# A change to a kernel

A Trainium2 kernel in Tile. Each change is traced through the code before it is run; then its result is given, and at the end why.

## The inputs

From the reference program:

~~~python
D_MODEL = 1024
BATCH = 1
SEQ = 512
DEPTH = 2
N_A_LAYERS = DEPTH // 2
N_B_LAYERS = DEPTH - N_A_LAYERS
SSM_GROUP = 16
SSM_GROUPS = D_MODEL // SSM_GROUP
SSM_STATE = 64
DT_MIN = 1e-3
DT_MAX = 1e-1
HEAD_DIM = 64
N_HEADS = D_MODEL // HEAD_DIM
DILATED_BRANCHES = ((128, 1), (512, 4), (2048, 16))
N_BRANCHES = len(DILATED_BRANCHES)
BRANCH_WIDTH = N_HEADS * HEAD_DIM
Q_WIDTH = N_BRANCHES * BRANCH_WIDTH
D_FF = 4 * D_MODEL
BLOCK = 128
EPS = 1e-6
NEG = -1e30
kernel_name = "yoco_s5_dilated_attn_hybrid"
_drawn_inputs = setup_inputs
def setup_inputs(seed: int = 0) -> dict:
    key = jax.random.key(seed)
    ks = jax.random.split(key, 24)
    f32 = jnp.float32
    def nrm(k, shape, std):
        return jax.random.normal(k, shape, f32) * std
    n_idx = jnp.arange(SSM_STATE, dtype=f32)
    gp = (N_A_LAYERS, SSM_GROUPS, SSM_STATE)
    return {
        "x": nrm(ks[0], (BATCH, SEQ, D_MODEL), 1.0),
        "c": nrm(ks[1], (BATCH, D_MODEL), 1.0),
        "ln_g": 1.0 + nrm(ks[2], (DEPTH, 2, D_MODEL), 0.02),
        "ada_w": nrm(ks[3], (DEPTH, 2, D_MODEL, 3 * D_MODEL), 0.5 * D_MODEL ** -0.5),
        "ada_b": nrm(ks[4], (DEPTH, 2, 3 * D_MODEL), 0.02),
        "ssm_lam_re": -0.5 + nrm(ks[5], gp, 0.01),
        "ssm_lam_im": math.pi * n_idx + nrm(ks[6], gp, 0.01),
        "ssm_log_dt": jax.random.uniform(ks[7], (N_A_LAYERS, SSM_GROUPS), f32, math.log(DT_MIN), math.log(DT_MAX)),
        "ssm_b_re": nrm(ks[8], gp + (SSM_GROUP,), (2 * SSM_GROUP) ** -0.5),
        "ssm_b_im": nrm(ks[9], gp + (SSM_GROUP,), (2 * SSM_GROUP) ** -0.5),
        "ssm_c_re": nrm(ks[10], (N_A_LAYERS, SSM_GROUPS, SSM_GROUP, SSM_STATE), 0.5),
        "ssm_c_im": nrm(ks[11], (N_A_LAYERS, SSM_GROUPS, SSM_GROUP, SSM_STATE), 0.5),
        "ssm_d": nrm(ks[12], (N_A_LAYERS, D_MODEL), 1.0),
        "ssm_w_glu": nrm(ks[13], (N_A_LAYERS, D_MODEL, 2 * D_MODEL), D_MODEL ** -0.5),
        "kv_g": 1.0 + nrm(ks[14], (D_MODEL,), 0.02),
        "kv_ada_w": nrm(ks[15], (D_MODEL, 2 * D_MODEL), 0.5 * D_MODEL ** -0.5),
        "kv_ada_b": nrm(ks[16], (2 * D_MODEL,), 0.02),
        "w_kv": nrm(ks[17], (D_MODEL, 2 * Q_WIDTH), D_MODEL ** -0.5),
        "attn_w_q": nrm(ks[18], (N_B_LAYERS, D_MODEL, Q_WIDTH), D_MODEL ** -0.5),
        "attn_w_o": nrm(ks[19], (N_B_LAYERS, BRANCH_WIDTH, D_MODEL), BRANCH_WIDTH ** -0.5),
        "mlp_w1": nrm(ks[20], (DEPTH, D_MODEL, D_FF), D_MODEL ** -0.5),
        "mlp_w2": nrm(ks[21], (DEPTH, D_FF, D_MODEL), D_FF ** -0.5),
        "final_g": 1.0 + nrm(ks[22], (D_MODEL,), 0.02),
    }
def setup_inputs(seed=0):
    import zlib
    import numpy as np
    out = dict(_drawn_inputs(seed))
    spreads = {}
    factors = {'ln_g': 4.254, 'ssm_lam_re': 8.0, 'kv_g': 8.0, 'kv_ada_b': 8.0, 'final_g': 2.835}
    for name, (base, spread) in spreads.items():
        noise = np.random.default_rng([zlib.crc32(name.encode()), seed]).standard_normal(out[name].shape)
        drawn = base * np.exp(spread * noise) if base else spread * noise
        out[name] = __import__('jax').numpy.asarray(drawn.astype(out[name].dtype))
    for name, factor in factors.items():
        out[name] = (out[name] * factor).astype(out[name].dtype)
    return out
~~~

## The kernel

This version passes the check below. Parts that the changes do not touch are left out, as marked.

~~~python
import math
from contextlib import ExitStack, contextmanager
import concourse.bass as bass
import concourse.tile as tile
from concourse import mybir
from concourse._compat import with_exitstack
F32 = mybir.dt.float32
F32R = mybir.dt.float32r
AF = mybir.ActivationFunctionType
ALU = mybir.AluOpType
P = 128
D = 1024
KT = D // P
T = 512
FF = 4 * D
L = 8
NC = T // L
GI = 32
EPS = 1e-6
MAGIC = 1.5 * 2.0 ** 23
TWO_PI_1 = 6.28125
TWO_PI_2 = 0.0019350051879882812
TWO_PI_3 = 2.0 * math.pi - TWO_PI_1 - TWO_PI_2
NEG = -1e30
C_ID = 0
C_ONE = 128
C_SWAP = 256
C_DK = 384
C_SG = 416
C_REP = 418
C_MSK = 546
C_BLK = 562
C_MOD = 566
C_N = 598
HALF = [slice(0, T // 2), slice(T // 2, T)]
M_W = [64 * (qb + 1) + (256 if qb else 128) for qb in range(4)]
# ... lines 37 to 69 left out
class Trunk:
    def __init__(self, ctx, tc, a, out):
        self.tc, self.nc, self.a, self.out = tc, tc.nc, a, out
        self.dbg = {}
        self.sb = ctx.enter_context(tc.tile_pool(name="sb", bufs=1))
        self.ps = ctx.enter_context(tc.tile_pool(name="ps", bufs=1, space=bass.MemoryType.PSUM))
        self.dram = ctx.enter_context(tc.tile_pool(name="dr", bufs=1, space=bass.MemoryType.DRAM))
        self.n = 0
    def t(self, shape, tag, bufs=1, dt=F32):
        self.n += 1
        return self.sb.tile(shape, dt, name=f"{tag}_{self.n}", tag=tag, bufs=bufs)
    def w(self, shape, dt=F32):
        return self.t(shape, "W", 13, dt)
    def hid(self, shape, dt=F32):
        return self.t(shape, "hid", 4, dt)
    def mm_ps(self):
        self.n += 1
        return self.ps.tile([P, 512], F32, name=f"mm{self.n}", tag="mm", bufs=4)
    def aux_ps(self):
        self.n += 1
        return self.ps.tile([P, 512], F32, name=f"aux{self.n}", tag="aux", bufs=4)
# ... lines 91 to 127 left out
    def vectors(self):
        nc = self.nc
        self.vec = {}
        for gi, (grp, n, nat) in enumerate(self.vec_rows):
            pt = self.aux_ps()
            nc.tensor.transpose(pt[:, 0:n], nat, self.ident[0:n, 0:n])
            col = self.t([P, n], f"vcol{gi}")
            nc.scalar.copy(col, pt[:, 0:n])
            o = 0
            for name, _, m in grp:
                self.vec[name] = col[:, o:o + m]
                o += m
    def load_x(self):
        nc, a = self.nc, self.a
        xn = [self.hid([P, 4, 512]) for _ in range(2)]
        xv = a["x"][0].rearrange("(c i l) (s f) -> i s c l f", i=2, l=4, s=2)
        for i in range(2):
            for s in range(2):
                nc.sync.dma_start(xn[i][s * 64:(s + 1) * 64], xv[i, s])
        self.x_nat = xn
        self.h = [self.t([P, T], f"h{k}") for k in range(KT)]
    def norm_x(self):
        nc = self.nc
        xn = self.x_nat
        ss = self.t([P, L], "ss")
        junk = self.t([P, 512], "sqs")
        for l in range(L):
            nc.scalar.activation(junk, xn[l // 4][:, l % 4], AF.Square, accum_out=ss[:, l:l + 1])
        pt = self.aux_ps()
        nc.tensor.matmul(pt[:, 0:L], self.swap, ss, start=True, stop=True)
        self.rs = self.t([P, L], "rs")
        nc.scalar.activation(self.rs, pt[:, 0:L], AF.Sqrt, bias=self.eps, scale=1.0 / D)
        self.xg = [self.w([P, 16, L, 16]) for _ in range(2)]
    def scale_x(self, hf):
        for l in range(L):
            self.nc.scalar.activation(self.xg[hf][:, :, l], self.x_nat[l // 4][:, l % 4, hf * 256:(hf + 1) * 256]
                                      .rearrange("p (g c) -> p g c", c=16), AF.Identity, scale=self.rs[:, l:l + 1])
    def transpose_x(self, fts):
        nc = self.nc
        for ft in fts:
            for hb in range(2):
                pt = self.mm_ps().rearrange("p (r s c) -> p r s c", r=4, s=2)
                for r in range(4):
                    nc.tensor.transpose(pt[:, r], self.x_nat[hb][:, r, ft * P:(ft + 1) * P], self.ident)
                for s in range(2):
                    hv = self.h[ft + 4 * s].rearrange("p (c l) -> p l c", l=L)
                    nc.scalar.copy(hv[:, hb * 4:hb * 4 + 4], pt[:, :, s, :])
    def skip(self):
        nc = self.nc
        pt = self.aux_ps()
        nc.tensor.transpose(pt[0:32, 0:64], self.dn.rearrange("g e c -> g (e c)"), self.ident[0:64, 0:64])
        self.dT = self.t([32, 64], "dT")
        nc.scalar.copy(self.dT, pt[0:32, 0:64])
# ... lines 181 to 193 left out
    def ada_load(self, fts):
# ... lines 195 to 208 left out
        return tiles
    def ada_dot(self, pa, tiles, ks):
        nc = self.nc
        n = tiles[0].shape[-1]
        for k in ks:
            for j in range(4):
                nc.tensor.matmul(pa[j * 32:(j + 1) * 32, 0:n], self.cb[:, k], tiles[k][:, j // 2, j % 2],
                                 start=(k == 0), stop=(k == KT - 1), tile_position=(0, j * 32))
# ... lines 217 to 240 left out
        def finish():
            nc.vector.tensor_copy(m.rearrange("p i f s g -> p (i f s g)"), pm[:, 0:ng * 6])
            nc.vector.scalar_tensor_tensor(m[:, 1], m[:, 1], 1.0, m[:, 2], ALU.add, ALU.mult)
        return finish
    def ssm_in_tr(self, ft):
        nc = self.nc
        self.unit[ft] = self.unit[ft] or {}
        self.unit[ft]["ups"] = []
        xg = self.xg[ft // 2]
        for hb in range(2):
            pt = self.mm_ps().rearrange("p (g x) -> p g x", g=4)
            for j in range(4):
                g = ft % 2 * 8 + hb * 4 + j
                nc.tensor.transpose(pt[:, j], xg[:, g].rearrange("p l c -> p (l c)"), self.ident)
            self.unit[ft]["ups"].append(pt)
    def ssm_in(self, ft):
        nc = self.nc
        u = self.unit[ft]
        ut = u["uu"][:, 0]
        for hb, pt in enumerate(u["ups"]):
            sh, g = [self.mod[ft][:, i, :, hb * 4:hb * 4 + 4].rearrange("p s g -> p g s")
                     .unsqueeze(3).broadcast_to([P, 4, 2, NC]) for i in range(2)]
            uv = ut[:, hb * 4:hb * 4 + 4].rearrange("p g (s c) -> p g s c", s=2)
            nc.vector.tensor_tensor(uv, pt.rearrange("p g (s c) -> p g s c", s=2), g, ALU.mult)
            nc.vector.tensor_tensor(uv, uv, sh, ALU.add)
    def cmul(self, eng, outr, outi, ar, ai, br, bi, t1, t2):
        eng.tensor_tensor(outr, ar, br, ALU.mult)
        eng.tensor_tensor(t1, ai, bi, ALU.mult)
        eng.tensor_tensor(outi, ar, bi, ALU.mult)
        eng.tensor_tensor(t2, ai, br, ALU.mult)
        eng.tensor_tensor(outr, outr, t1, ALU.subtract)
        eng.tensor_tensor(outi, outi, t2, ALU.add)
    def pinned(self, *only):
        @contextmanager
        def cm():
            start = len(self.nc.cur_bb.bb.instructions)
            yield
            last = {}
            nc = self.nc
            engines = [e.engine for e in only or (nc.tensor, nc.scalar, nc.vector, nc.gpsimd)]
            for i in self.nc.cur_bb.bb.instructions[start:]:
                if i.engine not in engines:
                    continue
                if i.engine in last:
                    self.after(i, last[i.engine])
                last[i.engine] = i
        return cm()
    def ssm_params(self):
        nc, a = self.nc, self.a
        v = nc.vector
        G = 64
# ... lines 292 to 320 left out
        def two(y):
            return y.unsqueeze(1).broadcast_to([G, 2, G])
# ... lines 323 to 355 left out
        for vw, o, sgn in ((bn.rearrange("g i (n c) -> g c (i n)", c=16), bc[0], ((1, 1), (-1, 1))),
                           (cn.rearrange("g c i n -> g c (i n)"), bc[1], ((1, -1), (1, 1)))):
            for hb in range(2):
# ... lines 359 to 362 left out
                for j in range(2):
# ... lines 364 to 367 left out
                    for i in range(2):
                        od, pd = ov[i * 64:i * 64 + 64], pv[(i ^ j) * 64:(i ^ j) * 64 + 64]
                        if sgn[j][i] == 1:
                            nc.scalar.copy(od, pd)
                        else:
                            nc.scalar.mul(od, pd, -1.0)
        self.dn = dn
        self.q, self.qx = q, qx
    def ssm_powers(self):
# ... lines 377 to 379 left out
        G = 64
# ... lines 381 to 393 left out
        for s in range(2):
            rows = slice(s * 64, s * 64 + 64)
            v.tensor_copy(rq[rows], pt[rows, 2:5, s * GI:(s + 1) * GI])
        self.r8 = rq[:, 2]
# ... lines 398 to 400 left out
        while n < 8:
            br = pwr[:, n - 1:n].broadcast_to([P, n, G])
            bi = pwi[:, n - 1:n].broadcast_to([P, n, G])
            lo, hi = slice(8 - 2 * n, 8 - n), slice(8 - n, 8)
            self.cmul(pool, pcr[:, lo], pci[:, lo], pcr[:, hi], pci[:, hi], br, bi, t3[:, 0:n], t4[:, 0:n])
            m = min(n, 7 - n)
# ... lines 407 to 422 left out
        def grow(n, o, m):
            br = er[:, :, n:n + 1].broadcast_to([P, GI, m])
            bi = ei[:, :, n:n + 1].broadcast_to([P, GI, m])
            a, b = slice(o, o + m), slice(n + o, n + o + m)
            self.cmul(v, er[:, :, b], ei[:, :, b], er[:, :, a], ei[:, :, a], br, bi, ew[:, 0, :, 0:m], ew[:, 1, :, 0:m])
        for n in (1, 2, 4, 8):
# ... lines 429 to 433 left out
    def pw4(self, i, ft, s, n):
        g = s * GI + ft * 8
        return self.pw[i][:, 0:n, g:g + 8].rearrange("p l g -> p g l").unsqueeze(3).broadcast_to([P, 8, n, 16])
    def ch4(self, x, i, ft, s, n):
        g = s * GI + ft * 8
        return x[:, i, g:g + 8].unsqueeze(2).broadcast_to([P, 8, n, 16])
    def ssm_p_tiles(self, ft):
        u = self.unit[ft] = self.unit[ft] or {}
        u["pp"] = self.w([P, 16, 8, 16])
        u["pT"] = self.w([P, 16, P])
        u["zs"] = self.w([P, 4, 8, NC])
        u["uu"] = (self.w if ft < 2 else self.hid)([P, 2, 8, P])
    def ssm_p(self, ft, s, eng):
        u = self.unit[ft]
        pp = u["pp"][:, s * 8:s * 8 + 8]
        tp = u["zs"][:, 2 * s:2 * s + 2].rearrange("p i g c -> p (i g c)").rearrange("p (g l c) -> p g l c", g=8, c=16)
        eng.tensor_tensor(pp, self.pw4(2, ft, s, 8), self.ch4(self.bT, 0, ft, s, 8), ALU.mult)
        eng.tensor_tensor(tp, self.pw4(3, ft, s, 8), self.ch4(self.bT, 1, ft, s, 8), ALU.mult)
        eng.tensor_tensor(pp, pp, tp, ALU.add)
    def ssm_p_tr(self, ft, s):
        nc = self.nc
        u = self.unit[ft]
        for hb in (2 * s, 2 * s + 1):
            pt = self.aux_ps().rearrange("p (g x) -> p g x", g=4)
            for j in range(4):
                nc.tensor.transpose(pt[:, j], u["pp"][:, hb * 4 + j].rearrange("p l c -> p (l c)"), self.ident)
            nc.scalar.copy(u["pT"][:, hb * 4:hb * 4 + 4], pt)
    def ssm_q(self, ft, eng):
        nc = self.nc
# ... lines 463 to 466 left out
        for s in range(2):
            g = s * GI + ft * 8
            g8 = slice(s * 8, s * 8 + 8)
            b8 = bz[:, 0:512].rearrange("p (g x) -> p g x", x=32)[:, g8, 16:32]
            tb = fl[:, 896:1024].rearrange("p (g c) -> p g c", c=16)
            c0 = [self.pw[4 + i][:, g:g + 8].unsqueeze(2).broadcast_to([P, 8, 16]) for i in range(2)]
            eng.tensor_tensor(b8, c0[0], self.bT[:, 0, g:g + 8], ALU.mult)
            eng.tensor_tensor(tb, c0[1], self.bT[:, 1, g:g + 8], ALU.mult)
            eng.tensor_tensor(b8, b8, tb, ALU.add)
            nc.scalar.copy(q[:, g8, 0], self.cT[:, 0, g:g + 8])
            qs = q[:, g8, 1:8]
            tq = fl[:, 0:896].rearrange("p (g l c) -> p g l c", g=8, c=16)
            eng.tensor_tensor(qs, self.pw4(0, ft, s, 7), self.ch4(self.cT, 0, ft, s, 7), ALU.mult)
            eng.tensor_tensor(tq, self.pw4(1, ft, s, 7), self.ch4(self.cT, 1, ft, s, 7), ALU.mult)
            eng.tensor_tensor(qs, qs, tq, ALU.subtract)
        dk = u["dk"] = self.t([32, 16, 32], "rstd", 2)
        for s in range(2):
# ... lines 484 to 486 left out
    def ssm_k(self, ft):
# ... lines 488 to 491 left out
        for j in range(4):
            for i in range(3):
                for q_ in range(4):
                    g = j * 4 + q_
                    o = pk[q_ * 32:(q_ + 1) * 32, j]
                    if i == 0:
                        nc.tensor.matmul(o, bz[:, 32 * g + 16:32 * g + 48], q[:, g, 0:8].rearrange("p l c -> p (l c)"),
                                         start=True, stop=False)
                    elif i == 1:
                        nc.tensor.matmul(o[:, 16:], bz[:, 32 * g:32 * g + 32], q[:, g, 0:7].rearrange("p l c -> p (l c)"),
                                         start=False, stop=False)
                    else:
                        nc.tensor.matmul(o[:, 0:32], self.ident[0:32, 0:32], dk[:, g],
                                         start=False, stop=True, tile_position=(0, q_ * 32))
        u["pk"] = pk
    def ssm_k_copy(self, ft):
        nc = self.nc
        u = self.unit[ft]
        pk = u["pk"]
        mt = u["mt"] = self.mt[ft % 2]
        for a_ in range(4):
            z0 = 2 * a_ * 16
            ar = slice(a_ * 32, (a_ + 1) * 32)
            for q_ in range(4):
                nc.scalar.copy(mt[ar, q_, :, z0:], pk[q_ * 32:(q_ + 1) * 32, :, 0:P - z0])
    def ssm_d(self, ft):
        nc = self.nc
        u = self.unit[ft]
        ut, pT = u["uu"][:, 0], u["pT"]
        rt = u["rt"] = self.t([P, 8, NC], "sqs")
        nc.scalar.copy(rt[:, :, 1:], self.r8[:, ft * 8:ft * 8 + 8].unsqueeze(2).broadcast_to([P, 8, NC - 1]))
        nc.vector.memset(rt[:, :, 0], 0.0)
        pd = u["d"] = []
        for i in range(2):
            d = self.mm_ps().rearrange("p (g c) -> p g c", g=8)
            for gi in range(8):
                for s in range(2):
                    nc.tensor.matmul(d[s * 64:(s + 1) * 64, gi], pT[:, s * 8 + gi, i * 64:(i + 1) * 64],
                                     ut[:, gi, s * 64:(s + 1) * 64], start=True, stop=True)
            pd.append(d)
    def ssm_scan(self, ft, eng):
        nc = self.nc
        v = nc.vector
        u = self.unit[ft]
        gs = slice(ft * 8, ft * 8 + 8)
        er, ei = [x[:, gs] for x in self.rot]
        rt = u["rt"]
# ... lines 539 to 546 left out
        v.tensor_tensor(zr, zr, tm, ALU.add)
        v.tensor_tensor(zi, tn, zi, ALU.subtract)
        fl = "p g c -> p (g c)"
        for z, w in ((zr, wr), (zi, wi)):
            v.tensor_tensor_scan(w.rearrange(fl), rt.rearrange(fl), z.rearrange(fl), 0.0, ALU.mult, ALU.add)
        S = u["S"] = u["zs"][:, 0:2].rearrange("p i g c -> p (i g c)").rearrange("p (g s c) -> p g s c", s=2, c=NC)
        v.memset(S[:, :, :, 0], 0.0)
        n = NC - 1
        wr, wi, er, ei = [x[:, :, 0:n] for x in (wr, wi, er, ei)]
        for i, (a1, b1, op) in enumerate(((er, ei, ALU.subtract), (ei, er, ALU.add))):
            ta = self.t([P, 8, NC], "sg", 2)[:, :, 0:n]
            tb = self.t([P, 8, NC], "sg", 2)[:, :, 0:n]
            eng.tensor_tensor(ta, wr, a1, ALU.mult)
            eng.tensor_tensor(tb, wi, b1, ALU.mult)
            for s in range(2):
                rows = slice(s * 64, s * 64 + 64)
                v.tensor_tensor(S[i * 64:i * 64 + 64, :, s, 1:], ta[rows], tb[rows], op)
    def ssm_out(self, ft):
# ... lines 565 to 568 left out
        for hb in range(2):
            py = self.aux_ps().rearrange("p (g x) -> p g x", g=4)
            for jj in range(4):
                gi = hb * 4 + jj
                for s in range(2):
                    g = s * 8 + gi
                    nc.tensor.matmul(py[s * 64:(s + 1) * 64, jj], ut[:, gi, s * 64:(s + 1) * 64],
                                     mt[:, g % 4, g // 4], start=True, stop=False)
                for s in range(2):
                    g = s * 8 + gi
                    nc.tensor.matmul(py[s * 64:(s + 1) * 64, jj], S[:, gi, s],
                                     q[:, g].rearrange("p l c -> p (l c)"), start=False, stop=True)
            nc.scalar.copy(y[:, :, hb * 4:hb * 4 + 4], py.rearrange("p g (l c) -> p l g c", l=L))
        u["y"] = y
    def ssm_out_tr(self, ft):
# ... lines 584 to 594 left out
        for s in range(2):
            nc.scalar.copy(uz[:, 2 * s], z[s])
            self.z[ft + 4 * s] = (uz[:, 2 * s], uz[:, 2 * s + 1])
        def finish():
            for s in range(2):
                nc.vector.tensor_tensor(uz[:, 2 * s + 1], z[s], uz[:, 2 * s].bitcast(F32), ALU.subtract)
        return finish
    def next_weights(self, depth=3):
        while self.stream and len(self.ready) <= depth:
            self.ready.append(self.weights(self.stream.pop(0)))
        return self.ready.pop(0)
    def weight_stream(self):
        a = self.a
        w = a["ssm_w_glu"][0]
        s = [[w[:, ob * P:(ob + 1) * P], w[:, D + ob * P:D + (ob + 1) * P]] for ob in range(KT)]
        for layer in range(2):
            w1, w2 = a["mlp_w1"][layer], a["mlp_w2"][layer]
            for q in range(4):
                s += [[w1[:, q * D + c * 256:q * D + c * 256 + 256]] for c in range(4)]
                s += [[w2[q * D:(q + 1) * D, c * 256:c * 256 + 256]] for c in range(4)]
            if layer == 0:
                wk, wq, wo = a["w_kv"], a["attn_w_q"][0], a["attn_w_o"][0]
                for pair in range(KT):
                    if pair % 2 == 0:
                        s += [[wk[:, 3 * D + b * D + pair * P:3 * D + b * D + pair * P + 256]] for b in range(3)]
                    s += [[w_[:, b * D + pair * P:b * D + pair * P + P] for w_ in (wk, wq)] for b in range(3)]
                s += [[wo[:, c * 256:c * 256 + 256]] for c in range(4)]
        return s
    def weights(self, aps):
        nc = self.nc
        raw = self.w([P, KT, 256])
        o = 0
        for ap in aps:
            n = ap.shape[1]
            nc.sync.dma_start(raw[:, :, o:o + n], ap.rearrange("(k p) n -> p k n", p=P))
            o += n
        wh = self.w([P, KT, 256], F32R)
        nc.scalar.copy(wh, raw)
        wl = self.w([P, KT, 256], F32R)
        nc.vector.tensor_tensor(wl, raw, wh.bitcast(F32), ALU.subtract)
        return wh, wl
    def linear(self, w, u, outs, order=range(KT)):
        for i, o in enumerate(outs):
            for _ in self.linear_steps([x[:, :, i * P:(i + 1) * P] for x in w], u, o, order):
                pass
    def linear_steps(self, w, u, o, order=range(KT), stop=True, start=True):
        nc = self.nc
        wh, wl = w
        for k in order:
            uh, ul = u[k]
            nc.tensor.matmul(o, wh[:, k], uh, start=(start and k == order[0]), stop=False)
            nc.tensor.matmul(o, wh[:, k], ul, start=False, stop=False)
            nc.tensor.matmul(o, wl[:, k], uh, start=False, stop=(stop and k == order[-1]))
            yield
    def side(self, n):
        ends, self.ends = self.ends, []
        for _ in range(min(n, len(self.jobs))):
            self.ends.append(self.jobs.pop(0)())
        if not self.jobs:
            ends, self.ends = ends + self.ends, []
        for end in ends:
            end()
    def after(self, i, j):
        self.tc.add_manual_dep(
            i, j.name, mybir.DependencyInfo(mybir.DependencyClass.NoSync, mybir.DependencyReason.DATA), reason="order")
    def h_add(self, k, src, gate, stats, cs=slice(0, T)):
        nc = self.nc
        self.mark = nc.vector.scalar_tensor_tensor(self.h[k][:, cs], src[:, cs], gate[:, k:k + 1], self.h[k][:, cs],
                                                   ALU.mult, ALU.add).ins
        if stats:
            self.square(k, cs)
    def square(self, k, cs):
        nc = self.nc
        if k == 0:
            self.sq = self.t([P, T], "sqs")
        t = self.sq if k == 0 else self.t([P, T], "rstd" if k == KT - 1 else "sg", 2)
        nc.scalar.activation(t[:, cs], self.h[k][:, cs], AF.Square)
        if k == KT - 1:
            self.sq_last = t
        elif k:
            nc.vector.tensor_tensor(self.sq[:, cs], self.sq[:, cs], t[:, cs], ALU.add)
    def last_pair(self, wt, u, post, stats=True):
        ps = [self.mm_ps(), self.mm_ps()]
        for half in range(2):
            cs = HALF[half]
            uc = [(x[:, cs], y[:, cs]) for x, y in u]
            for j in range(2):
                for _ in self.linear_steps([x[:, :, j * P:(j + 1) * P] for x in wt], uc, ps[j][:, cs]):
                    pass
                post(j, ps, cs)
            self.rstd(half)
    def glu(self, gate):
        nc = self.nc
        u = [self.z[k] for k in range(KT)]
        for ob in range(KT):
            wt = self.next_weights(1 if ob < 2 else 3)
            sg = self.t([P, T], "sg", 2)
            def post(j, ps, cs):
                if j:
                    nc.scalar.activation(sg[:, cs], ps[1][:, cs], AF.Sigmoid)
                    nc.vector.tensor_tensor(sg[:, cs], ps[0][:, cs], sg[:, cs], ALU.mult)
                    self.h_add(ob, sg, gate, True, cs)
            if ob < KT - 1:
                ps = [self.mm_ps(), self.mm_ps()]
                self.linear(wt, u, ps, (0, 4, 1, 5, 2, 6, 3, 7))
                post(1, ps, slice(0, T))
                self.side(2)
            else:
                self.last_pair(wt, u, post)
    def rstd(self, half):
        nc = self.nc
        pa = self.aux_ps()
        for tb in range(2):
            ts = slice((half * 2 + tb) * P, (half * 2 + tb + 1) * P)
            for i, x in enumerate((self.sq, self.sq_last)):
                nc.tensor.matmul(pa[:, 256 + tb:257 + tb], x[:, ts], self.ones[:, 0:1], start=(i == 0), stop=(i == 1))
        r = self.t([P, 2], "rcol", 2)
        nc.scalar.activation(r, pa[:, 256:258], AF.Sqrt, bias=self.eps, scale=1.0 / D)
        nc.vector.reciprocal(r, r)
        self.rcol[half] = r
        if not self.columns_only:
            for tb in range(2):
                nc.tensor.matmul(pa[:, tb * P:(tb + 1) * P], r[:, tb:tb + 1].broadcast_to([P, P]), self.ident,
                                 start=True, stop=True)
            self.r[half] = pa[:, 0:256]
    def gain(self, g, scale, tag):
        o = self.t([P, KT], tag)
        self.nc.vector.scalar_tensor_tensor(o, scale, 1.0, g, ALU.add, ALU.mult)
        return o
    def modulate(self, g, shift, tiles):
        nc = self.nc
        u = [(tiles[k % 4][:, k // 4 * 2], tiles[k % 4][:, k // 4 * 2 + 1]) for k in range(KT)]
        for half in range(2):
            cs = HALF[half]
            for k in range(KT):
                t = self.t([P, 256], "sg", 2)
                uh, ul = [x[:, cs] for x in u[k]]
                nc.vector.scalar_tensor_tensor(t, self.h[k][:, cs], g[:, k:k + 1], self.r[half], ALU.mult, ALU.mult)
                nc.scalar.activation(uh, t, AF.Identity, bias=shift[:, k:k + 1])
                nc.vector.scalar_tensor_tensor(ul, t, shift[:, k:k + 1], uh.bitcast(F32), ALU.add, ALU.subtract)
        return u
    def uz_tiles(self):
        return [self.t([P, 4, T], f"uz{k}", dt=F32R) for k in range(4)]
    def hid_tiles(self):
        return [self.hid([P, 4, T], F32R) for _ in range(4)]
    def mlp(self, layer, ada, after=None):
        nc = self.nc
        lng = self.vec["ln_g"][:, (layer * 2 + 1) * 8:(layer * 2 + 2) * 8]
        g = self.gain(lng, ada[:, 8:16], f"gm{layer}")
        u = self.modulate(g, ada[:, 0:8], self.hid_tiles())
        gate = ada[:, 16:24]
        for q in range(4):
            ht = self.uz_tiles()
            hu = [(ht[k % 4][:, k // 4 * 2], ht[k % 4][:, k // 4 * 2 + 1]) for k in range(KT)]
            def act(f, ps):
                rl = self.t([P, T], "sg", 2)
                nc.scalar.activation(rl, ps, AF.Relu)
                nc.scalar.activation(hu[f][0], rl, AF.Square)
                nc.vector.tensor_tensor(rl, rl, rl, ALU.mult)
                nc.vector.tensor_tensor(hu[f][1], rl, hu[f][0].bitcast(F32), ALU.subtract)
            if q == 0:
                wt = [self.next_weights(), self.next_weights()]
                ps = [self.mm_ps(), self.mm_ps(), self.aux_ps(), self.aux_ps()]
                for half in range(2):
                    cs = HALF[half]
                    uc = [(x[:, cs], y[:, cs]) for x, y in u]
                    steps = [self.linear_steps([x[:, :, i % 2 * P:i % 2 * P + P] for x in wt[i // 2]], uc, ps[i][:, cs])
                             for i in range(4)]
                    for _ in range(KT):
                        for st in steps:
                            next(st)
                for i in range(4):
                    act(i, ps[i])
                self.side(2)
            for c in range(2 if q == 0 else 0, 4):
                wt = self.next_weights()
                ps = [self.mm_ps(), self.mm_ps()]
                self.linear(wt, u, ps)
                for j in range(2):
                    act(c * 2 + j, ps[j])
                self.side(1)
            for c in range(4):
                wt = self.next_weights()
                if q == 3 and c == 3:
                    self.last_pair(wt, hu, lambda j, ps, cs: self.h_add(6 + j, ps[j], gate, True, cs))
                    continue
                ps = [self.mm_ps(), self.mm_ps()]
                self.linear(wt, hu, ps)
                for j in range(2):
                    self.h_add(c * 2 + j, ps[j], gate, q == 3)
                self.side(1)
    def masks(self):
        nc = self.nc
        self.msk = self.t([P, sum(M_W)], "bz", dt=mybir.dt.bfloat16)
        m = self.w([P, sum(M_W)])
        nc.sync.dma_start(m, self.a["msk"])
        nc.gpsimd.tensor_copy(self.msk, m)
    def attn_scores(self, pair, u, kq):
        nc = self.nc
        qb, e = u // 2, u % 2
        n = 32 * (qb + 1)
        W = M_W[qb]
        rows = slice(e * 64, e * 64 + 64)
        ps = self.aux_ps()
        k1, q1 = kq[0]
        nc.tensor.matmul(ps[:, 2 * n:2 * n + P], q1[rows, qb * P:(qb + 1) * P], k1[rows, qb * P:(qb + 1) * P],
                         start=True, stop=True)
        if qb:
            nc.tensor.matmul(ps[:, 2 * n + P:2 * n + 2 * P], q1[rows, qb * P:(qb + 1) * P],
                             k1[rows, (qb - 1) * P:qb * P], start=True, stop=True)
        for b in (1, 2):
            kb, q_b = kq[b]
            kv_ = kb.rearrange("p (j r) -> p r j", r=4)
            qv = q_b.rearrange("p (j r) -> p r j", r=4)
            for r in range(4):
                nc.tensor.matmul(ps[r * 32:(r + 1) * 32, (b - 1) * n:b * n], qv[rows, r, qb * 32:(qb + 1) * 32],
                                 kv_[rows, r, 0:n], start=True, stop=True, tile_position=(e * 64, r * 32))
        o = sum(M_W[:qb])
        st = self.t([P, 4], "st", 4)
        nc.vector.tensor_tensor_reduce(ps[:, 0:W], ps[:, 0:W], self.msk[:, o:o + W], 1.0, -3e38,
                                       ALU.add, ALU.max, st[:, 0:1])
        nc.vector.tensor_scalar(st[:, 1:2], st[:, 0:1], -0.125, None, ALU.mult)
        p = self.t([P, T], "sg", 2)
        nc.scalar.activation(p[:, 0:W], ps[:, 0:W], AF.Exp, bias=st[:, 1:2], scale=0.125, accum_out=st[:, 2:3])
        nc.vector.reciprocal(st[:, 3:4], st[:, 2:3])
        return p, st
    def attn_turn(self, u, p, pt):
        nc = self.nc
        qb = u // 2
        n = 32 * (qb + 1)
        pp = self.aux_ps().rearrange("p (i x) -> p i x", i=4)
        for i in range(2):
            nc.tensor.transpose(pp[0:n, i], p[:, i * n:(i + 1) * n], self.ident)
        for i in range(2 if qb else 1):
            nc.tensor.transpose(pp[:, 2 + i], p[:, 2 * n + i * P:2 * n + (i + 1) * P], self.ident)
        pt = pt.rearrange("p (i x) -> p i x", i=4)
        if qb == 3:
            nc.vector.tensor_copy(pt, pp)
        else:
            nc.scalar.copy(pt[0:n, 0:2], pp[0:n, 0:2])
            w = 4 if qb else 3
            nc.vector.tensor_copy(pt[:, 2:w], pp[:, 2:w])
        return pt
    def attn_out(self, pair, u, pt, st, v, po, on):
        nc = self.nc
        qb, e = u // 2, u % 2
        n = 32 * (qb + 1)
        hd = (2 * pair + e) % 4
        vc = slice(hd * 64, hd * 64 + 64)
        oc = po[:, u * 64:u * 64 + 64]
        nc.tensor.matmul(oc, pt[:, 2], v[0][:, qb, vc], start=True, stop=False)
        if qb:
            nc.tensor.matmul(oc, pt[:, 3], v[0][:, qb - 1, vc], start=False, stop=False)
        for b in (1, 2):
            for r in range(4):
                rows = slice(r * 32, r * 32 + 32)
                nc.tensor.matmul(oc[rows], pt[0:n, b - 1, rows], v[b][0:n, r, vc],
                                 start=False, stop=(b == 2), tile_position=(0, r * 32))
        nc.vector.tensor_scalar(on[:, e * 64:e * 64 + 64], oc, st[:, 3:4], None, ALU.mult)
    def attention(self, adaq, adakv):
        nc, a = self.nc, self.a
        gk = self.gain(self.vec["kv_g"], adakv[:, 8:16], "gk")
        gq = self.gain(self.vec["ln_g"][:, 16:24], adaq[:, 8:16], "gq")
        ukv = self.modulate(gk, adakv[:, 0:8], self.hid_tiles())
        uq = self.modulate(gq, adaq[:, 0:8], self.uz_tiles())
        hs = self.dram.tile([KT, P, T], F32, name="h_spill")
        for k in range(KT):
            nc.sync.dma_start(hs[k], self.h[k])
        ow = [None] * KT
        kqs, vs, oparts = [None] * KT, [None] * 4, []
        def proj_v(quad):
            vs[quad] = []
            for b in range(3):
                wt = self.next_weights(2)
                n = quad * 3 + b
                if n % 2 == 0:
                    self.v2 = self.w([P, 2, 4, 256])
                vt = self.v2[:, n % 2]
                for half in range(2):
                    ps = self.mm_ps().rearrange("p (t n) -> p t n", t=2)
                    first = n == 0
                    order = [(j, k) for j in range(2) for k in range(KT)]
                    if first:
                        order = [(j, k) for k in range(KT) for j in range(2)]
                    for j, k in order:
                        tb = half * 2 + j
                        us = []
                        for x in ukv[k]:
                            us.append(x[:, tb * P:(tb + 1) * P] if b == 0 else
                                      x.rearrange("p (j r) -> p r j", r=4)[:, tb])
                        wh, wl = wt[0][:, k], wt[1][:, k]
                        nc.tensor.matmul(ps[:, j], us[0], wh, start=(k == 0 and not (first and j)), stop=False)
                        nc.tensor.matmul(ps[:, j], us[0], wl, start=False, stop=False)
                        nc.tensor.matmul(ps[:, j], us[1], wh, start=False,
                                         stop=(k == KT - 1 and not (first and j == 0)))
                        yield 0.327
                    nc.scalar.copy(vt[:, half * 2:half * 2 + 2], ps)
                vs[quad].append(vt)
        def proj_kq(pair):
            ta = self.w([P, 4, T])
            tb_ = self.w([P, 4, T])
            kq = [(ta[:, 0], ta[:, 1]), (ta[:, 2], ta[:, 3]), (tb_[:, 0], tb_[:, 1])]
            for b in range(3):
                wt = self.next_weights(2)
                for i, u in enumerate((ukv, uq)):
# ... lines 900 to 902 left out
                    if i == 0:
                        nc.scalar.copy(kq[b][0], ps)
                    elif b == 0:
                        nc.vector.tensor_copy(kq[b][1].rearrange("p (b r i) -> p b i r", b=4, r=4),
                                              ps.rearrange("p (b i r) -> p b i r", b=4, r=4))
                    else:
                        nc.vector.tensor_copy(kq[b][1], ps)
            kqs[pair] = (kq, [tb_[:, 2], tb_[:, 3]])
        uo = []
        def split_o(k):
            if not uo:
                self.uo_tiles = self.uz_tiles()
            oh, ol = [self.uo_tiles[k % 4][:, k // 4 * 2 + i] for i in range(2)]
            nc.scalar.copy(oh, ow[k])
            nc.vector.tensor_tensor(ol, ow[k], oh.bitcast(F32), ALU.subtract)
            uo.append((oh, ol))
        def out_part():
            while ow[KT - 2] is None:
                yield None
            for k in range(KT - 1):
                split_o(k)
            for c in range(2):
                wt = self.next_weights(2)
                for j in range(2 - c):
                    ps = self.mm_ps()
                    w = (wt[0][:, :, j * P:j * P + P], wt[1][:, :, j * P:j * P + P])
                    for _ in self.linear_steps(w, uo, ps, range(KT - 1), False):
                        yield 0.64
                    oparts.append((w, ps))
                if c == 1:
                    oparts.append(((wt[0][:, :, P:], wt[1][:, :, P:]), None))
        def feed():
            for pair in range(KT):
                if pair % 2 == 0:
                    yield from proj_v(pair // 2)
                yield from proj_kq(pair)
            yield from out_part()
        steps = feed()
        state = [0.0]
        def fill(t):
            state[0] += t
            while state[0] > 0:
                c = next(steps, None)
                if c is None:
                    state[0] = 0.0
                    return
                state[0] -= c
        KQ, V = 6 * 8 * 0.64, 12 * 8 * 0.327
        with self.pinned(nc.tensor):
            fill(KQ + V + 6)
            nxt = self.attn_scores(0, 0, kqs[0][0])
            turn_back = None
            for pair in range(KT):
                per = (KQ + V * (pair % 2) if pair < KT - 1 else 3 * 7 * 0.64) / 24
                po = self.mm_ps()
                for u in range(8):
                    p, st = nxt
                    pt = self.attn_turn(u, p, kqs[pair][1][u % 2])
                    fill(per)
                    if u < 7:
                        nxt = self.attn_scores(pair, u + 1, kqs[pair][0])
                    elif pair < KT - 1:
                        nxt = self.attn_scores(pair + 1, 0, kqs[pair + 1][0])
                    fill(per)
                    if turn_back:
                        turn_back()
                        turn_back = None
                    if u % 2 == 0:
                        on = self.t([P, P], f"vnat{u // 2 % 2}")
                    self.attn_out(pair, u, pt, st, vs[pair // 2], po, on)
                    fill(per)
                    if u % 2:
                        def turn_back(qb=u // 2, on=on, po=po, pair=pair):
                            nc.tensor.transpose(po[:, qb * P:(qb + 1) * P], on, self.ident)
                            if qb == 3:
                                o = ow[pair] = self.t([P, T], f"h{pair}")
                                nc.vector.tensor_copy(o.rearrange("p (b i r) -> p b r i", b=4, r=4),
                                                      po.rearrange("p (b r i) -> p b r i", b=4, r=4))
            fill(1000)
            turn_back()
        split_o(KT - 1)
        self.h = [self.t([P, T], f"h{k}") for k in range(KT)]
        for k in range(KT):
            nc.sync.dma_start(self.h[k], hs[k])
        gate = adaq[:, 16:24]
        for m in range(4):
            w, ps = oparts[m]
            part = ps is not None
            if not part:
                ps = self.mm_ps()
            for _ in self.linear_steps(w, uo, ps, [KT - 1] if part else range(KT), True, not part):
                pass
            self.h_add(m, ps, gate, True)
        wt = self.next_weights()
        ps = [self.mm_ps(), self.mm_ps()]
        self.linear(wt, uo, ps)
        for j in range(2):
            self.h_add(4 + j, ps[j], gate, True)
        self.last_pair(self.next_weights(), uo, lambda j, ps, cs: self.h_add(6 + j, ps[j], gate, True, cs))
    def final(self):
        nc = self.nc
        g = self.vec["final_g"]
        f = []
        for k in range(KT):
            if k % 4 == 0:
                ft = self.w([P, 4, T])
            f.append(ft[:, k % 4])
        for half in range(2):
            cs = HALF[half]
            for k in range(KT):
                nc.scalar.activation(f[k][:, cs], self.h[k][:, cs], AF.Identity, scale=g[:, k:k + 1])
            for tb in range(2):
                ts = slice((half * 2 + tb) * P, (half * 2 + tb + 1) * P)
                o = self.w([P, D])
                for hf in range(2):
                    pt = self.aux_ps()
                    for k in range(4):
                        nc.tensor.transpose(pt[:, k * P:(k + 1) * P], f[hf * 4 + k][:, ts], self.ident)
                    ov = o[:, hf * 512:(hf + 1) * 512]
                    r = self.rcol[half][:, tb:tb + 1]
                    if hf:
                        nc.scalar.activation(ov, pt, AF.Identity, scale=r)
                    else:
                        nc.vector.tensor_scalar(ov, pt, r, None, ALU.mult)
                nc.sync.dma_start(self.out[0, ts], o)
    def ada_jobs(self, w, ncols, b, tag, shared=(1,)):
        nc = self.nc
        nk = ncols // P
        o = self.t([P, nk], tag)
        part = self.t([P, nk * 4], "apart", 2)
        def job(c0):
            raw = self.w([P, KT, 256])
            nc.sync.dma_start(raw, w[:, c0:c0 + 256].rearrange("(k p) n -> p k n", p=P))
            if c0 // 256 % 4 in shared:
                for k in range(KT):
                    nc.scalar.activation(raw[:, k], raw[:, k], AF.Identity, scale=self.cs[:, k:k + 1])
                for n in (4, 2, 1):
                    nc.gpsimd.tensor_tensor(raw[:, 0:n], raw[:, 0:n], raw[:, n:2 * n], ALU.add)
                acc, tr = raw[:, 0], raw[:, 1]
            else:
                acc, tr = self.t([P, 256], "aacc"), raw[:, 0]
                nc.vector.tensor_scalar(acc, raw[:, 0], self.cs[:, 0:1], None, ALU.mult)
                for k in range(1, KT):
                    nc.vector.scalar_tensor_tensor(acc, raw[:, k], self.cs[:, k:k + 1], acc, ALU.mult, ALU.add)
            def tail():
                i = nc.vector.transpose(tr, acc)
                if tr is not raw[:, 0] and self.mark is not None:
                    self.after(i.ins, self.mark)
                nc.vector.tensor_reduce(part[:, c0 // 32:c0 // 32 + 8], tr.rearrange("p (n i) -> p n i", i=32),
                                        mybir.AxisListType.X, ALU.add)
                if c0 + 256 == ncols:
                    finish()
            return tail
        def finish():
            pa = self.aux_ps()
            pv = part.rearrange("p (k c) -> p c k", c=4)
            for c in range(4):
                nc.tensor.matmul(pa[c * 32:(c + 1) * 32, 0:nk], self.cst[:, C_MOD:C_MOD + 32], pv[:, c],
                                 start=True, stop=True, tile_position=(0, c * 32))
            nc.vector.tensor_tensor(o, pa[:, 0:nk], b, ALU.add)
        for c0 in range(0, ncols, 256):
            self.jobs.append(lambda c0=c0: job(c0))
        return o
    def ssm(self, pool, dve):
        self.mod = [None] * 4
        self.vectors_load()
        w0 = self.ada_load([0])
# ... lines 1070 to 1094 left out
        for n in range(4):
# ... lines 1096 to 1111 left out
                if n == 0:
                    mod_end = self.ada_first([1, 2, 3], d1)
                self.ssm_in_tr(n + 1)
                self.ssm_q(n + 1, pool)
                self.ssm_p(n + 1, 1, dve)
            if n == 0:
                mod_end()
            else:
                end()
            if n < 3:
                self.ssm_p_tr(n + 1, 1)
            self.ssm_k_copy(n)
            if n == 0:
                self.scale_x(1)
        self.ssm_out(3)
        self.ssm_out_tr(3)()
    def run(self):
        nc, a = self.nc, self.a
        stop = getattr(self, "stop", None)
        self.jobs, self.ends, self.mark = [], [], None
        self.r, self.rcol, self.columns_only = [None] * 2, [None] * 2, False
        self.stream, self.ready = self.weight_stream(), []
        self.setup()
        self.z = [None] * KT
        self.unit = [None] * 4
        pool, dve = nc.gpsimd, nc.vector
        self.ssm_params()
        with self.pinned():
            self.ssm(pool, dve)
        ab = self.vec["ada_b"]
        gate = self.ada_jobs(a["ada_w"][0, 0][:, 2 * D:], D, ab[:, 16:24], "ada00", ())
        self.side(4)
        ada01 = self.ada_jobs(a["ada_w"][0, 1], 3 * D, ab[:, 24:48], "ada01")
        self.glu(gate)
        if stop == "h1":
            return
        self.side(len(self.jobs))
        adaq = self.ada_jobs(a["ada_w"][1, 0], 3 * D, ab[:, 48:72], "ada10")
        adakv = self.ada_jobs(a["kv_ada_w"], 2 * D, self.vec["kv_b"], "adakv")
        ada11 = self.ada_jobs(a["ada_w"][1, 1], 3 * D, ab[:, 72:96], "ada11")
        self.mlp(0, ada01)
        if stop == "h2":
            return
        self.side(len(self.jobs))
        self.masks()
        self.attention(adaq, adakv)
        if stop == "h3":
            return
        self.columns_only = True
        self.mlp(1, ada11)
        if stop == "h4":
            return
        self.final()
@with_exitstack
def trunk_kernel(ctx, tc, a, out):
    Trunk(ctx, tc, a, out).run()
_INS = ["x", "c", "ln_g", "ada_w", "ada_b", "ssm_lam_re", "ssm_lam_im", "ssm_log_dt", "ssm_b_re", "ssm_b_im",
        "ssm_c_re", "ssm_c_im", "ssm_d", "ssm_w_glu", "kv_g", "kv_ada_w", "kv_ada_b", "w_kv",
        "attn_w_q", "attn_w_o", "mlp_w1", "mlp_w2", "final_g"]
def kernel(**inputs):
    import numpy as _np
    import concourse.bacc as _bacc
    import concourse.tile as _tile
    from concourse import mybir as _mybir
    from concourse.bass_utils import run_bass_kernel_spmd as _run
    nc = _bacc.Bacc("TRN2", target_bir_lowering=False, num_devices=1)
    arrays, args = {}, {}
    given = {name: inputs[name] for name in _INS}
    given.update(_constants())
    for name, value in given.items():
        v = _np.ascontiguousarray(value)
        arrays[f"in_{name}_dram"] = v
        args[name] = nc.dram_tensor(f"in_{name}_dram", v.shape, _mybir.dt.from_np(v.dtype),
                                    kind="ExternalInput").ap()
    out = nc.dram_tensor("out_0_dram", (1, T, D), F32, kind="ExternalOutput").ap()
    with _tile.TileContext(nc, schedule_with_timeline_sim=True) as tc:
        trunk_kernel(tc, args, out)
    r = _run(nc, [arrays], core_ids=[0])
    return r.results[0]["out_0_dram"]
~~~

## The check

Each version is built for the chip and then run in the instruction-level simulator with its race detector on. The run must end, and the outputs must be finite and agree with the reference within bounds. A version can fail by a data race, a semaphore race, a deadlock, NaN or inf, wrong values, a read of memory that it has not written, or a refusal by the build. The simulator fills memory that was never written with NaN and refuses most reads of bytes that still belong to an earlier tile. Tile gives a tile its slot at its first write; tiles of one tag take their slots in the order in which the code first writes them, while other ready work may be reordered; a deadlock over slots is found when the kernel is built.

## Change 1, to the kernel above

~~~diff
--- before.py
+++ after.py
@@ -737,12 +737,11 @@
         return [self.t([P, 4, T], f"uz{k}", dt=F32R) for k in range(4)]
     def hid_tiles(self):
         return [self.hid([P, 4, T], F32R) for _ in range(4)]
-    def mlp(self, layer, ada, after=None):
+    def mlp(self, layer, ada, gate):
         nc = self.nc
         lng = self.vec["ln_g"][:, (layer * 2 + 1) * 8:(layer * 2 + 2) * 8]
         g = self.gain(lng, ada[:, 8:16], f"gm{layer}")
         u = self.modulate(g, ada[:, 0:8], self.hid_tiles())
-        gate = ada[:, 16:24]
         for q in range(4):
             ht = self.uz_tiles()
             hu = [(ht[k % 4][:, k // 4 * 2], ht[k % 4][:, k // 4 * 2 + 1]) for k in range(KT)]
@@ -851,7 +850,7 @@
                 nc.tensor.matmul(oc[rows], pt[0:n, b - 1, rows], v[b][0:n, r, vc],
                                  start=False, stop=(b == 2), tile_position=(0, r * 32))
         nc.vector.tensor_scalar(on[:, e * 64:e * 64 + 64], oc, st[:, 3:4], None, ALU.mult)
-    def attention(self, adaq, adakv):
+    def attention(self, adaq, adakv, gate):
         nc, a = self.nc, self.a
         gk = self.gain(self.vec["kv_g"], adakv[:, 8:16], "gk")
         gq = self.gain(self.vec["ln_g"][:, 16:24], adaq[:, 8:16], "gq")
@@ -984,7 +983,6 @@
         self.h = [self.t([P, T], f"h{k}") for k in range(KT)]
         for k in range(KT):
             nc.sync.dma_start(self.h[k], hs[k])
-        gate = adaq[:, 16:24]
         for m in range(4):
             w, ps = oparts[m]
             part = ps is not None
@@ -1139,26 +1137,33 @@
         with self.pinned():
             self.ssm(pool, dve)
         ab = self.vec["ada_b"]
-        gate = self.ada_jobs(a["ada_w"][0, 0][:, 2 * D:], D, ab[:, 16:24], "ada00", ())
+        def ada(n, gate):
+            c0, c1 = (2, 3) if gate else (0, 2)
+            return self.ada_jobs(a["ada_w"][n // 2, n % 2][:, c0 * D:c1 * D], (c1 - c0) * D,
+                                 ab[:, n * 24 + c0 * 8:n * 24 + c1 * 8], f"ada{n}{c0}")
+        gates = [ada(0, True)]
         self.side(4)
-        ada01 = self.ada_jobs(a["ada_w"][0, 1], 3 * D, ab[:, 24:48], "ada01")
-        self.glu(gate)
+        ada1 = ada(1, False)
+        self.glu(gates[0])
         if stop == "h1":
             return
         self.side(len(self.jobs))
-        adaq = self.ada_jobs(a["ada_w"][1, 0], 3 * D, ab[:, 48:72], "ada10")
+        gates.append(ada(1, True))
         adakv = self.ada_jobs(a["kv_ada_w"], 2 * D, self.vec["kv_b"], "adakv")
-        ada11 = self.ada_jobs(a["ada_w"][1, 1], 3 * D, ab[:, 72:96], "ada11")
-        self.mlp(0, ada01)
+        ada2 = ada(2, False)
+        gates.append(ada(2, True))
+        ada3 = ada(3, False)
+        gates.append(ada(3, True))
+        self.mlp(0, ada1, gates[1])
         if stop == "h2":
             return
         self.side(len(self.jobs))
         self.masks()
-        self.attention(adaq, adakv)
+        self.attention(ada2, adakv, gates[2])
         if stop == "h3":
             return
         self.columns_only = True
-        self.mlp(1, ada11)
+        self.mlp(1, ada3, gates[3])
         if stop == "h4":
             return
         self.final()
~~~

### Trace

1. The diff, hunk by hunk.
   - `mlp` loses the unused `after` and the line `gate = ada[:, 16:24]`. It takes `gate` as an argument.
   - `attention` takes `gate` as an argument, and its line `gate = adaq[:, 16:24]` is removed.
   - `run` gains a local `ada(n, gate)`. It queues either the shift and scale columns 0:2D or the gate columns 2D:3D, under the tag `f"ada{n}{c0}"`.
   - The layer 0 gate now takes the default `shared=(1,)` instead of `()`.
   - Before `mlp(0, ...)` the queue is now gate 1, `adakv`, ada2, gate 2, ada3, gate 3. Formerly the whole of ada01 was queued before `glu`.

2. Tags and shapes. The tags are ada02, ada10, ada12, ada20, ada22, ada30, ada32 and adakv, with no two equal. Shift and scale tiles have nk = 16 columns, and their readers use `ada[:, 0:8]` and `ada[:, 8:16]`, which fit. Gate tiles have nk = 8, and `gate[:, k:k + 1]` with k up to 7 fits. The old total was 8 + 3·24 = 80 columns plus adakv; the new total is 8 + 3·(16 + 8) = 80. The `apart` slot shrinks, since its largest nk·4 falls from 96 to 64. Space does not grow.

3. Slices and biases. For n = 1 with a gate, `ab[:, n * 24 + c0 * 8:n * 24 + c1 * 8]` gives 40:48. The old gate was columns 16:24 of `ab[:, 24:48]`, which is again 40:48. The shift and scale give 24:40. The weight slices `[:, 2D:3D]` and `[:, 0:2D]` match these. The values computed by the jobs are the same columns as before.

4. `shared` for layer 0's gate. Job 1 of the four (c0 = 256, 1 % 4 = 1) now scales on ScalarE and adds on `nc.gpsimd` over `raw`, which is an SBUF tile. The adds use `raw[:, 0:n]` and `raw[:, n:2 * n]` for n = 4, 2, 1, so GpSimd meets no PSUM operand. `self.mark` is still None there, so no manual edge is made. This use is legal.

5. Is gate 0 finished before `glu` reads it? `ada(0, True)` queues 1024/256 = 4 jobs. `self.side(4)` pops all four, `self.jobs` becomes empty, and `if not self.jobs: ends, self.ends = ends + self.ends, []` runs all four tails. The fourth meets `c0 + 256 == ncols` and calls `finish()`, which writes the tile. Closed by that line.

6. Are ada10's 16 columns finished before `mlp(0)`? Eight jobs are queued. `glu` calls `side(2)` for ob = 0..6. The fourth call empties the queue and runs every remaining tail. The later `self.side(len(self.jobs))` is `side(0)` with nothing left. `self.ends` is empty when gate 1 is queued.

7. Is gate 1 written before its first reader? The queue at entry of `mlp(0)` is 4 jobs of gate 1, 8 of adakv, 8 of ada2, 4 of gate 2, 8 of ada3 and 4 of gate 3, that is 36. `side` takes the old `ends`, runs new jobs whose tails go into `self.ends`, and then runs only the old ends, unless the queue is empty. Tails therefore lag one call behind their jobs.

8. By hand, with t0..t3 the tails of gate 1.
   - q = 0, after the four `act` calls, `self.side(2)`: jobs 0 and 1 run, old ends are none, `self.ends` = [t0, t1].
   - c = 2, `self.side(1)`: job 2 runs, then t0 and t1; `self.ends` = [t2].
   - c = 3, `self.side(1)`: job 3 runs, then t2; `self.ends` = [t3]. The queue still holds 32 jobs, so the flush for an empty queue does not apply.
   - Second loop, c = 0: `self.linear(wt, hu, ps)`, then `self.h_add(c * 2 + j, ps[j], gate, q == 3)` for j = 0 and 1.
   - Only after that comes `self.side(1)`: adakv's job 0 runs, then t3, and t3 has c0 = 768, 768 + 256 = 1024 = ncols, so `finish()` runs here.

9. What do those two `h_add` calls read? `nc.vector.scalar_tensor_tensor(self.h[k][:, cs], src[:, cs], gate[:, k:k + 1], ...)` reads `gate[:, 0:1]` and `gate[:, 1:2]`. The tile is `o = self.t([P, nk], tag)` with tag ada12. Its only writer is `nc.vector.tensor_tensor(o, pa[:, 0:nk], b, ALU.add)` in `finish`, which is traced after both reads. Tags are distinct, so no earlier tile supplies the bytes under that name. Tracking by access history makes the later write wait on these reads; it cannot put the write in front of them. The reads are of a tile without a prior write. In the code before the change the gate was columns 16:24 of ada01, completed during `glu`, so the reads were covered.

10. Could anything call `side` in between? `next_weights` and `linear` do not, and `act` does not. The counts 2 + 1 + 1 are fixed by `self.side(2)` and by `range(2 if q == 0 else 0, 4)` with its `self.side(1)`. The finding stands: one call short.

11. The remaining places. Total `side` jobs in `mlp(0)`: q = 0 gives 4 + 4 = 8, q = 1 and 2 give 8 each, and q = 3 gives 4 + 3 = 7, since c = 3 continues. That is 31 of 36. The following `self.side(len(self.jobs))` runs the last 5 and flushes all tails. Gates 2 and 3, ada2, ada3 and adakv are thus complete before `attention` and `mlp(1, ...)`.

12. Rotation of `part`, tag `apart`, bufs 2: each set is finished within one later `side` call, and at most two sets overlap, so the two slots serve. No cycle is seen.

13. Weighing. One fault, independent of schedule: the first two `h_add` calls of `mlp(0)` use gate columns whose tile has had no write. Whether the builder rejects such an unplaced tile or the simulator meets it as NaN, the cause is a read of unwritten memory; the NaN itself would be a consequence. The forecast is a failure of the uninitialised-read kind, with a build-time refusal the next likeliest form.

Verdict before the run: it reads memory that it has not written, or goes out of bounds (chance of passing: 3 in 100).

### Result

The version read memory that it had not written, or went out of bounds.

~~~text
RuntimeError: Attempt to read data for sbuf tensor ada12_299_2344 (id: 209) accessed memory that's uninitialized
~~~

## Trying a fix

Steps 8 and 9 found it: the message's `ada12` is gate 1's tile, tag `f"ada{n}{c0}"` with n = 1, c0 = 2. Its `finish()` comes one `side` call after the first `h_add`. One more job in the opening call moves that tail ahead.

~~~diff
--- before.py
+++ after.py
@@ -765,5 +765,5 @@
                 for i in range(4):
                     act(i, ps[i])
-                self.side(2)
+                self.side(3)
             for c in range(2 if q == 0 else 0, 4):
                 wt = self.next_weights()
~~~

Jobs 0 to 2 run first, job 3 at c = 2, and at c = 3 adakv's first job and t3 with `finish()`, before any `h_add`. Three pending raws, two used and three ready weight pairs make 13 W slots. The single `aacc` slot turns over through tails, as under `side(4)`. Then 32 of 36 jobs run in `mlp(0)`, and the later flush takes four. The remaining risk is a slot cycle or a hidden later fault. Chance of passing: 88 in 100.

The patched version passed the check.

The uninitialised read is gone and the check passes, which shows that gate 1's tile is complete before its readers; the patched version was not run on a chip. The patch cures the fault and keeps every part of the change. It brings job 2 into the opening call, so three `raw` tiles are open together there, and the jobs behind it move up by one. The printed code shows no other gate read ahead of its tail, since the rest are flushed before `attention`.

## Why change 1 failed

The rule comes from the code and the message: a tile must be written before its first traced reader, and a deferred writer counts only from the point where its tail is traced.

In the kernel before the change, the gate was `ada[:, 16:24]` of ada01. Its 12 jobs drained during `glu`, on the sixth `self.side(2)`, where the empty queue flushed all tails.

A chip would be harmed too (not run): by the code no write precedes the reads, so h[0] and h[1] would be updated with whatever those bytes held.

The trace in hindsight. Step 8 decided it and holds: the hand count 2 + 1 + 1 and the one-call lag of the tails. Step 9 holds in naming the tile. Step 13 left open whether the builder or the simulator would object; the result is an uninitialised read of a placed tensor, not a refusal or a NaN in an output.

To carry over. When one deferred computation is split and part of it is queued later, count the job calls up to the first reader of each piece, including any lag between a job and the tail that writes its result.
